# A change to a kernel

A Trainium2 kernel in Tile. Each change is traced through the code before it is run; then its result is given, and at the end why.

## The inputs

From the reference program:

~~~python
D_MODEL = 1024
BATCH = 1
SEQ = 256
DEPTH = 2
DEC_BATCH = 1
DEC_SEQ = 512
PAST_LEN = 128
N_HEADS = 8
N_KV_HEADS = 2
HEAD_DIM = 128
GROUP = N_HEADS // N_KV_HEADS
ATTN_W = N_HEADS * HEAD_DIM
KV_W = N_KV_HEADS * HEAD_DIM
Q_BLOCK = 128
ROPE_THETA = 10000.0
ROPE_AXIS_DIM = HEAD_DIM // 2
GRID_W = 64
D_CONV = 1024
CONV_K = 31
N_BRANCH = 2
D_FF = -(-8 * D_MODEL // (3 * 256)) * 256
EPS = 1e-6
D_IN = ATTN_W + 2 * KV_W + 2 * D_CONV + N_BRANCH * D_MODEL
kernel_name = "hybrid_conv_axial_gqa_encoder"
_drawn_inputs = setup_inputs
def setup_inputs(seed: int = 0) -> dict:
    key = jax.random.key(seed)
    ks = jax.random.split(key, 20)
    f32 = jnp.float32
    def nrm(k, shape, scale):
        return jax.random.normal(k, shape, f32) * scale
    def gain(k, shape):
        return 1.0 + 0.02 * jax.random.normal(k, shape, f32)
    return {
        "x_prompt": nrm(ks[0], (BATCH, SEQ, D_MODEL), 1.0),
        "x_sample": nrm(ks[1], (DEC_BATCH, DEC_SEQ, D_MODEL), 1.0),
        "g_mix": gain(ks[2], (DEPTH, D_MODEL)),
        "w_in": nrm(ks[3], (DEPTH, D_MODEL, D_IN), D_MODEL ** -0.5),
        "g_q": gain(ks[4], (DEPTH, HEAD_DIM)),
        "g_k": gain(ks[5], (DEPTH, HEAD_DIM)),
        "w_dw": nrm(ks[6], (DEPTH, CONV_K, D_CONV), CONV_K ** -0.5),
        "b_dw": nrm(ks[7], (DEPTH, D_CONV), 0.02),
        "ln_g": gain(ks[8], (DEPTH, D_CONV)),
        "ln_b": nrm(ks[9], (DEPTH, D_CONV), 0.02),
        "w_pw": nrm(ks[10], (DEPTH, D_CONV, D_MODEL), D_CONV ** -0.5),
        "b_gate": nrm(ks[11], (DEPTH, N_BRANCH * D_MODEL), 0.02),
        "w_out": nrm(ks[12], (DEPTH, D_MODEL, D_MODEL), D_MODEL ** -0.5),
        "g_ffn": gain(ks[13], (DEPTH, D_MODEL)),
        "w_gu": nrm(ks[14], (DEPTH, D_MODEL, 2 * D_FF), D_MODEL ** -0.5),
        "w_down": nrm(ks[15], (DEPTH, D_FF, D_MODEL), D_FF ** -0.5),
        "g_final": gain(ks[16], (D_MODEL,)),
    }
def setup_inputs(seed=0):
    import zlib
    import numpy as np
    out = dict(_drawn_inputs(seed))
    spreads = {}
    factors = {'g_mix': 4.723,
     'g_q': 8.0,
     'g_k': 8.0,
     'b_dw': 2.964,
     'ln_g': 4.964,
     'ln_b': 5.701,
     'b_gate': 8.0,
     'g_ffn': 2.757,
     'g_final': 2.861}
    for name, (base, spread) in spreads.items():
        noise = np.random.default_rng([zlib.crc32(name.encode()), seed]).standard_normal(out[name].shape)
        drawn = base * np.exp(spread * noise) if base else spread * noise
        out[name] = __import__('jax').numpy.asarray(drawn.astype(out[name].dtype))
    for name, factor in factors.items():
        out[name] = (out[name] * factor).astype(out[name].dtype)
    return out
~~~

## The kernel

This version passes the check below. Parts that the changes do not touch are left out, as marked.

~~~python
import heapq
from collections import deque
from contextlib import ExitStack
import numpy as np
import concourse.bacc as bacc
import concourse.bass as bass
import concourse.tile as tile
from concourse import mybir
from concourse.bass_utils import run_bass_kernel_spmd
from concourse.masks import make_identity
F32 = mybir.dt.float32
F32R = mybir.dt.float32r
BF16 = mybir.dt.bfloat16
AF = mybir.ActivationFunctionType
ALU = mybir.AluOpType
AX = mybir.AxisListType
P = 128
D = 1024
KC = D // P
NP, NS = 256, 512
T = NP + NS
NT = T // P
L = 2
H, KV, HD = 8, 2, 128
GROUP = H // KV
CK = 31
PAD = CK // 2
DFF = 2816
NFF = DFF // P
EPS = 1e-6
GRID_W = 64
THETA = 10000.0
SPLITS = ((0, NP), (NP, NS))
LAST = ((0, 512), (512, 256))
HN = T // 2
HALVES = ((0, HN), (HN, HN))
KH = KC // 2
ZP = PAD + NP + PAD + NS + PAD
ZOFF = (PAD, PAD + NP + PAD)
CONV_N = ZP - 2 * PAD
V_GMIX, V_GFFN, V_GFIN, V_BDW, V_LNG, V_LNB, V_BGATE, V_WDW = 0, 8, 16, 24, 32, 40, 48, 64
VEC = V_WDW + CK * KC
W_QB, W_KB, W_VB = 0, H * HD, H * HD + KV * HD
W_U = W_VB + KV * HD
class Clock:
    def __init__(self):
        self.now = 0.0
        self.heap = []
        self.seq = 0
        self.dve = 0.0
        self.chains = [deque() for _ in range(3)]
        self.turn = 0
        self.waiting = deque()
        self.pump = lambda: None
    def at(self, dt, fn):
        heapq.heappush(self.heap, (self.now + dt, self.seq, fn))
        self.seq += 1
    def later(self, dt, fn):
        once = Once(fn)
        self.at(dt, once)
        return once
    def tick(self):
        while self.heap and self.heap[0][0] <= self.now:
            heapq.heappop(self.heap)[2]()
        while self.dve < self.now + TAP_AHEAD and self.tap():
            pass
        self.pump()
    def tap(self):
        for c in self.chains[:2]:
            if not c and self.waiting:
                c.extend(self.waiting.popleft())
        n = len(self.chains)
        for i in range(n):
            c = self.chains[(self.turn + i) % n]
            if c:
                self.turn = (self.turn + i + 1) % n
                c.popleft()()
                return True
        return False
    def left(self):
        return sum(len(c) for c in self.chains) + sum(len(c) for c in self.waiting)
    def force(self, y):
        while (y.normed is None or y.normed.fn is not None) and (self.heap or self.left()):
            if not self.tap():
                t, _, fn = heapq.heappop(self.heap)
                self.now = max(self.now, t)
                fn()
    def drain(self):
        while self.heap or self.left():
            while self.heap:
                t, _, fn = heapq.heappop(self.heap)
                self.now = max(self.now, t)
                fn()
            while self.tap():
                pass
    def vector(self, us):
        self.dve = max(self.dve, self.now) + us
class Vector:
    def __init__(self, engine, clock):
        self.engine, self.clock = engine, clock
    def spend(self, n):
        while n > 30:
            self.engine.memset(self.scratch[:, :min(150, n)], 0.0)
            n -= 190
    def __getattr__(self, name):
        f = getattr(self.engine, name)
        def call(out, *args, **kw):
            n = 1
            for d in (args[0].shape if name == "tensor_reduce" else out.shape)[1:]:
                n *= d
            self.clock.vector(n / 960.0 + (TAP_MORE if n == CONV_N else 0.13))
            r = f(out, *args, **kw)
            if name == "scalar_tensor_tensor" and n > 700:
                self.spend(300)
            elif name == "tensor_tensor" and all(bass.MemoryType.PSUM not in str(a.tensor.__class__) + str(getattr(a.tensor, "space", "")) + str(getattr(a, "space", "")) for a in args[:2]):
                self.spend(int(0.45 * n))
            return r
        return call
class Once:
    def __init__(self, fn):
        self.fn = fn
    def __call__(self):
        fn, self.fn = self.fn, None
        if fn is not None:
            fn()
# ... lines 126 to 128 left out
    def need(self, p):
        pass
def trunk(tc, x_in, x_tok, w_a, w_qkv, w_pw, w_out, w_gu, w_down, vecs, gqk, rope, y_out):
# ... lines 132 to 135 left out
        def __getattr__(self, name):
            f = getattr(nc.gpsimd, name)
            def call(out, *args, **kw):
                r = f(out, *args, **kw)
                n = 1
                for d in out.shape[1:]:
                    n *= d
                if name == "tensor_tensor" and n > 200:
                    nc.gpsimd.memset(Pool.scratch[:, :min(90, int(0.1 * n))], 0.0)
                return r
            return call
    pool_ = Pool()
    with ExitStack() as ctx:
        cst = ctx.enter_context(tc.tile_pool(name="cst", bufs=1))
        vector.scratch = cst.tile([P, 150], F32, name="scrv")
        Pool.scratch = cst.tile([P, 90], F32, name="scrp")
        wpool = ctx.enter_context(tc.tile_pool(name="wpool", bufs=1))
        upool = ctx.enter_context(tc.tile_pool(name="upool", bufs=1))
        spool = ctx.enter_context(tc.tile_pool(name="spool", bufs=1))
        psum = ctx.enter_context(tc.tile_pool(name="psum", bufs=1, space=bass.MemoryType.PSUM))
        dram = ctx.enter_context(tc.tile_pool(name="dram", bufs=1, space=bass.MemoryType.DRAM))
        m_dram = [[dram.tile([P, T], F32, name=f"m_dram{l}_{j}") for j in range(KC)] for l in range(L)]
        g_dram = [[dram.tile([P, T], F32, name=f"g_dram{l}_{j}") for j in range(KC)] for l in range(L)]
        x_dram = [dram.tile([P, T], F32, name=f"x_dram{j}") for j in range(KC)]
        def UC(name, dtype=F32):
            return upool.tile([P, CONV_N], dtype, name=name, tag="U", bufs=N_U)
        def U(name, dtype=F32):
            return UC(name, dtype)[:, :T]
        def Z(name, n=ZP, dtype=F32):
            return wpool.tile([P, n], dtype, name=name, tag="z", bufs=N_Z)
        def HT(name, dtype=F32, n=512):
            return upool.tile([P, n], dtype, name=name, tag="H", bufs=N_H)
        def XP(name, shape=(P, D), dtype=F32):
            return wpool.tile(list(shape), dtype, name=name, tag="xp", bufs=N_XP)
        def X(name, j):
            return XP(name)[:, :T] if j < N_XP else U(name)
        def PS(name):
            return psum.tile([P, 512], F32, name=name, tag="s", bufs=8)
        def S(name, n):
            return spool.tile([P, n], F32, name=name, tag="small", bufs=24)
        def vcol(l, base, j):
            return vec[:, l * VEC + base + j: l * VEC + base + j + 1]
        def mm(out, lhsT, rhs, start, stop, us=None):
            nc.tensor.matmul(out, lhsT, rhs, start=start, stop=stop)
            clock.now += us or out.shape[-1] / 2400.0
        def turn(out, in_):
            nc.tensor.transpose(out, in_, ident)
            clock.now += 0.109
        def act(out, in_, func=AF.Copy, **kw):
            nc.scalar.activation(out, in_, func, **kw)
        def sub_lo(engine, lo, x, hi):
            engine.tensor_tensor(lo, x, hi.bitcast(F32), op=ALU.subtract)
        def rsqrt(out, in_, scale, eps):
            pool_.tensor_scalar(in_, in_, scale, eps, op0=ALU.mult, op1=ALU.add)
            pool_.tensor_tensor(out, in_, nhalf[:, :in_.shape[-1]], op=ALU.pow)
        class Stage:
            def __init__(self, name, src):
                self.name, self.src, self.tile, self.last = name, src, None, None
            def load(self):
                self.tile = wpool.tile([P, 1024], F32, name="st_" + self.name, tag="w", bufs=N_W)
                nc.sync.dma_start(self.tile, self.src)
        class Unit:
            size = 2
            def __init__(self, name, stages):
                self.name, self.stages, self.out, self.live = name, stages, None, False
                for stage in stages:
                    stage.last = self
            def make(self, engines):
                hi = wpool.tile([P, 1024], F32R, name="hi_" + self.name, tag="w", bufs=N_W)
                lo = wpool.tile([P, 1024], F32R, name="lo_" + self.name, tag="w", bufs=N_W)
                stage = self.stages[0].tile
                act(hi, stage)
                n = 1024 // len(engines)
                for i, e in enumerate(engines):
                    sl = slice(i * n, (i + 1) * n)
                    sub_lo(e, lo[:, sl], stage[:, sl], hi[:, sl])
                self.out = (hi, lo)
        class Quarter(Unit):
            size = 1
            def __init__(self, name, quad, m):
                super().__init__(f"{name}m{m}", [stage for stage in quad.stages if stage])
                self.quad, self.m = quad, m
            def make(self, engines):
                src = self.quad.operand(self.m)
                both = wpool.tile([P, 1024], F32R, name="wq_" + self.name, tag="w", bufs=N_W)
                hi, lo = both[:, :512], both[:, 512:]
                act(hi, src)
                sub_lo(engines[0], lo, src, hi)
                self.out = (hi, lo)
        class Quad:
            def __init__(self, name, stages, cut):
                self.name, self.stages, self.cut, self.sums = name, stages, cut, {}
            def total(self, i):
                if i not in self.sums:
                    b = lambda r, c: self.cut(self.stages, r, c)
                    x, z = {1: lambda: (b(1, 2), b(1, 1)), 2: lambda: (b(2, 2), self.total(1)),
                            3: lambda: (b(2, 2), b(1, 2)), 4: lambda: (b(2, 1), self.total(2))}[i]()
                    t = HT(f"T{i}_{self.name}")
                    vector.tensor_tensor(t, x, z, op=ALU.subtract)
                    self.sums[i] = t
                return self.sums[i]
            def operand(self, m):
                return {1: lambda: self.cut(self.stages, 1, 1), 2: lambda: self.cut(self.stages, 2, 1),
                        3: lambda: self.cut(self.stages, 2, 2), 4: lambda: self.total(4), 5: lambda: self.total(1),
                        6: lambda: self.total(2), 7: lambda: self.total(3)}[m]()
        class Weights:
            def __init__(self):
                self.all, self.stages = [], []
                self.loaded, self.staged, self.ready, self.live, self.next = 0, 0, 0, 0, 0.0
            def add(self, name, srcs):
                new = []
                for i, src in enumerate(srcs):
                    stage = Stage(f"{name}_{i}", src)
                    self.stages.append(stage)
                    new.append(Unit(f"{name}_{i}", [stage]))
                self.all.extend(new)
                return new
            def add_quads(self, name, pairs, cut, order):
                quads = []
                for i, srcs in enumerate(pairs):
                    stages = [Stage(f"{name}_{2 * i + j}", src) if src is not None else None for j, src in enumerate(srcs)]
                    self.stages.extend(stage for stage in stages if stage)
                    quads.append(Quad(f"{name}_{i}", stages, cut))
                new = [Quarter(f"{name}_{e}", quads[e], m) for m, e in order]
                self.all.extend(new)
                return new
            def load(self):
                ahead = self.live <= N_WH - 2 and self.ready < len(self.all) and self.all[self.ready].size == 1
                if self.loaded < len(self.stages) and self.staged < N_WS + 2 * ahead:
                    self.stages[self.loaded].load()
                    self.loaded += 1
                    self.staged += 1
                    return True
                return False
            def here(self, w):
                return all(stage.tile is not None for stage in w.stages)
            def split(self, engines=(pool_,)):
                w = self.all[self.ready]
                while not self.here(w):
                    assert self.load()
                assert self.live + w.size + max(self.staged, N_WS) <= N_W
                self.live += w.size
                w.live = True
                w.make(engines)
                self.staged -= sum(stage.last is w for stage in w.stages)
                self.ready += 1
                self.next = max(self.next, clock.now + W_STEP[w.size - 1])
            def pump(self):
                while self.load():
                    pass
                if self.ready < len(self.all) and clock.now >= self.next:
                    w = self.all[self.ready]
                    if self.here(w) and self.live + w.size + max(self.staged, N_WS) <= N_W:
                        self.split()
            def get(self, w):
                while w.out is None:
                    self.split()
                return w.out
            def free(self, w):
                if w.live:
                    w.live = False
                    self.live -= w.size
        class Handle:
            def __init__(self, srcs):
                self.srcs = srcs
            def __getitem__(self, i):
                return weights.get(self.srcs[i])
            def free(self, *idx):
                for i in idx or range(len(self.srcs)):
                    weights.free(self.srcs[i])
        class Stream:
            def __init__(self):
                self.blocks, self.index = [], {}
                self.n, self.gen, self.ws, self.work = 0, None, None, 0.0
            def add(self, keys, name, srcs, body):
                self.put(keys, weights.add(name, srcs), body)
            def put(self, keys, units, body):
                for key in keys:
                    self.index[key] = len(self.blocks)
                self.blocks.append((Handle(units), body))
# ... lines 316 to 331 left out
            def run(self, end, stop=None):
                while self.work < end:
                    if stop is not None and self.done(stop):
                        return
                    if not self.step():
                        return
            def done(self, key):
                i = self.index[key]
                return self.n > i + 1 or (self.n == i + 1 and self.gen is None)
            def until(self, key):
                while not self.done(key):
                    self.step()
# ... lines 344 to 346 left out
        PASSES = ((0, 0), (0, 1), (1, 0))
        class Wide:
            def __init__(self, name):
                self.name, self.t = name, {}
            def cols(self, k, b, s):
                n = SPLITS[s][1]
                if s not in self.t:
                    self.t[s] = [wpool.tile([P, KC * n], F32R, name=f"{self.name}{v}{s}", tag=f"Q{s}", bufs=2)
                                 for v in "hl"]
                return self.t[s][b][:, k * n:(k + 1) * n]
            def cut(self, k, b, i):
                s, e = (0, i) if i < 2 else (1, i - 2)
                return self.cols(k, b, s)[:, e * P:(e + 1) * P]
        class Chunks(list):
            def cols(self, k, b, s):
                t0, n = HALVES[s]
                return self[k][b][:, t0:t0 + n]
        class Seven:
            ROOM = (("Q1", KC * 512), ("Q1", KC * 512), ("Q0", KC * 256), ("Q0", KC * 256))
            def __init__(self, name):
                self.name, self.piece, self.free, self.n = name, {}, [], 0
            def cols(self, m, k, b):
                if (m, k, b) not in self.piece:
                    if not self.free:
                        if self.n < len(self.ROOM):
                            tag, n = self.ROOM[self.n]
                            t = wpool.tile([P, n], F32R, name=f"{self.name}_{self.n}", tag=tag, bufs=2)
                        else:
                            t, n = U(f"{self.name}_{self.n}", F32R), T
                        self.n += 1
                        self.free = [t[:, i * HN:(i + 1) * HN] for i in range(n // HN)]
                    self.piece[m, k, b] = self.free.pop(0)
                return self.piece[m, k, b]
# ... lines 380 to 399 left out
        def proj_a(w, hT, s, name, parts=SPLITS):
            t0, n = parts[s]
            ps = PS(name)
            per = 4 if s == 0 else 2
            for k in range(KC):
                for p, (a, b) in enumerate(PASSES):
                    mm(ps[:, :n], w[a][:, k * P:(k + 1) * P], hT.cols(k, b, s),
                       k == 0 and p == 0, k == KC - 1 and p == 2)
                if k % per == per - 1 and k < KC - 1:
                    yield
            yield
            return ps
        def proj_two(ws, hT, s, names, parts=SPLITS):
            t0, n = parts[s]
            ps = [PS(name) for name in names]
            for k in range(KC):
                for w, o in zip(ws, ps):
                    for p, (a, b) in enumerate(PASSES):
                        mm(o[:, :n], w[a][:, k * P:(k + 1) * P], hT.cols(k, b, s),
                           k == 0 and p == 0, k == KC - 1 and p == 2)
                if k % 2 and k < KC - 1:
                    yield
            yield
            return ps
        def proj_b(ws, hT, i, name):
            ps = PS(name)
            for k in range(KC):
                wk = slice((k % 4) * 256, (k % 4 + 1) * 256)
                for p, (a, b) in enumerate(PASSES):
                    mm(ps[:, :256], hT.cut(k, b, i), ws[k // 4][a][:, wk],
                       k == 0 and p == 0, k == KC - 1 and p == 2)
                if k == 3:
                    yield
            yield
            return ps
        class Norm:
            def __init__(self, name, x, gain, parts, out, place=False, to=None, more=None, each=None, own=None):
                self.name, self.x, self.gain, self.parts, self.out = name, x, gain, parts, out
                self.place, self.to = place, to
                self.more = more or [[] for _ in parts]
                self.lows, self.each, self.own = [], each, own or {}
                self.ss = U(name + "ss")
                self.jobs = [[] for _ in parts]
# ... lines 443 to 468 left out
                def var():
                    ps = PS(f"{self.name}var{p}")
                    for i in range(m):
                        mm(ps[:, 2 * i:2 * i + 2], self.ss[:, t0 + i * P:t0 + (i + 1) * P], ones[:, 0:2], True, True, 0.1)
                    vector.tensor_copy(vs, ps[:, :2 * m].rearrange("p (i c) -> p i c", c=2)[:, :, 0])
                    rsqrt(vs, vs, 1.0, EPS)
                def spread():
                    vector.tensor_copy(rb.rearrange("p (i c) -> p i c", c=P),
                                       vs.rearrange("p (i c) -> p i c", c=1).broadcast_to([P, m, P]))
                def flip():
                    rstd.append(PS(f"{self.name}R{p}"))
                    for i in range(m):
                        turn(rstd[0][:, i * P:(i + 1) * P], rb[:, i * P:(i + 1) * P])
                def scale(i):
                    def f():
                        if i < KC:
                            j = i
                            t = (self.to(j, p) if self.to else self.x[j][:, t0:t0 + n] if self.place
                                 else HT(f"{self.name}t{j}_{p}")[:, :n])
                            vector.scalar_tensor_tensor(t, self.x[j][:, t0:t0 + n], self.gain(j), rstd[0][:, :n],
                                                        op0=ALU.mult, op1=ALU.mult)
                            last.append(self.out(j, p, t))
                        if i:
                            last[i - 1]()
                    return f
# ... lines 494 to 507 left out
            def need(self, p, more=None):
                jobs = self.jobs[p]
                for f in jobs if more is None else jobs[:len(jobs) - len(self.more[p]) + more]:
                    f()
                self.low()
            def low(self):
                for f in self.lows:
                    f()
                self.lows.clear()
        def split_into(y, which, name):
            def out(j, p, t):
                if getattr(y, which) is None:
                    setattr(y, which, Wide(name))
                h = getattr(y, which)
                act(h.cols(j, 0, p), t)
                return lambda: sub_lo(pool_ if j % 4 in LO_POOL[p] else vector, h.cols(j, 1, p), t, h.cols(j, 0, p))
            return out
        def layer_blocks(l):
# ... lines 526 to 534 left out
            def tables():
                y.tabs = []
                gqk_sb = HT(nm("gqk"))
                rope_sb = XP(nm("rope"), (P, 2, 512))
                nc.sync.dma_start(gqk_sb, gqk)
                nc.sync.dma_start(rope_sb, rope.rearrange("a p c -> p a c"))
                clock.at(3.0, lambda: table_products(gqk_sb, rope_sb))
# ... lines 542 to 556 left out
            def rope_body(w, name, done):
                def body(ws):
                    tab = y.tabs[w]
                    ss = S(f"{name}ss", 2 * NT)
                    rr = spool.tile([P, 2 * NT], F32, name=name + "r", tag="srq", bufs=4)
                    holders = [U(f"{name}r{i}") for i in range(2)]
                    outs, pre = {}, []
                    def rotate(i, ps):
# ... lines 565 to 568 left out
                        junk = spool.tile([P, HD], BF16, name=f"{name}junk{i}", tag="jk", bufs=2)
# ... lines 570 to 579 left out
                        def rest():
                            for f in range(2):
                                pool_.tensor_tensor(t5[:, :, :, f], r5[:, :, :, 1 - f],
                                                        s5[:, :, :, f].broadcast_to([P, 2, 2, 32]), op=ALU.mult)
                            pool_.tensor_tensor(dst, dst, t2, op=ALU.add)
                        pre.append(clock.later(0.5, rest))
                    def norms():
                        rsqrt(rr, ss, 1.0 if w == 0 else 1.0 / HD, (HD if w == 0 else 1) * EPS)
                    def scale_k():
                        for i in range(NT):
                            for h in range(2):
                                dst = holders[i // 3][:, (i % 3) * 256 + h * HD:(i % 3) * 256 + (h + 1) * HD]
                                act(dst, dst, AF.Copy, scale=rr[:, 2 * i + h:2 * i + h + 1])
# ... lines 593 to 622 left out
            def set_k(outs, rr, f):
                y.k, y.k_flip = outs, f
            def set_q(g):
                def done(outs, rr, f):
                    y.q[g], y.srq[g] = (outs, f), rr
                return done
            def v_body(ws):
                y.v = [(U(nm(f"vhi{h}"), F32R), U(nm(f"vlo{h}"), F32R)) for h in range(KV)]
                for i in range(NT):
                    y.norm.need(0 if i < 2 else 1)
                    ps = yield from proj_b(ws, y.hT, i, nm(f"v{i}"))
                    sl = slice(i * P, (i + 1) * P)
                    for h in range(KV):
                        act(y.v[h][0][:, sl], ps[:, h * HD:(h + 1) * HD])
                    for h in range(KV):
                        sub_lo(vector, y.v[h][1][:, sl], ps[:, h * HD:(h + 1) * HD], y.v[h][0][:, sl])
            def conv(j, z):
                wcol = lambda k: vcol(l, V_WDW, k * KC + j)
                def first():
                    y.y[j] = UC(nm(f"y{j}"))
                    vector.tensor_scalar(y.y[j], z[:, :CONV_N], wcol(0), vcol(l, V_BDW, j), op0=ALU.mult, op1=ALU.add)
                def tap(k):
                    def f():
                        vector.scalar_tensor_tensor(y.y[j], z[:, k:k + CONV_N], wcol(k), y.y[j],
                                                    op0=ALU.mult, op1=ALU.add)
                    return f
                def last():
                    y.z_live -= 1
                    tap(CK - 1)()
                    clock.at(1.5, add)
                def add():
                    if y.ysum is None:
                        y.ysum = XP(nm("ysum"))[:, :CONV_N]
                        pool_.tensor_copy(y.ysum, y.y[j])
                    else:
                        engine = vector if y.convs == KC - 1 else pool_
                        engine.tensor_tensor(y.ysum, y.ysum, y.y[j], op=ALU.add)
                    y.convs += 1
                    if y.convs == KC:
                        clock.at(LN_AFTER, lambda: channel_norm(y))
# ... lines 663 to 687 left out
                def gate():
                    for s, (t0, n) in enumerate(SPLITS):
                        zz = z[:, ZOFF[s]:ZOFF[s] + n]
                        vector.tensor_tensor(zz, zz, sg[:, t0:t0 + n], op=ALU.mult)
                    conv(j, z)
                def sig(dt):
                    act(sg, sg, AF.Sigmoid)
                    clock.at(dt, gate)
                y.sig.append((True, sig))
            def ag_body(*js):
                def body(ws):
                    parts = [{} for _ in js]
                    for s in range(2):
                        for e, j in enumerate(js):
                            yield from ag_half(j, ws, 2 * e, s, parts[e])
                            if len(js) > 1:
                                flush(y)
                return body
# ... lines 706 to 716 left out
                    def sig(dt):
                        act(sg, sg, AF.Sigmoid, bias=vcol(l, V_BGATE, idx))
                        y.gated.add(idx)
                        if idx >= KC:
                            clock.at(dt, lambda: nc.sync.dma_start(g_dram[l][idx - KC], sg))
# ... lines 722 to 740 left out
                def gate():
                    for s, ps in pcs:
                        b0, b = SPLITS[s]
                        vector.tensor_tensor(gj[:, b0:b0 + b], ps[:, :b], gj[:, b0:b0 + b], op=ALU.mult)
                    vector.tensor_tensor(mj[:, sl], mj[:, sl], gj[:, sl], op=ALU.add)
                    if t0 == 0:
                        y.mT.append((U(nm(f"mThi{j}"), F32R), U(nm(f"mTlo{j}"), F32R)))
                    hi, lo = y.mT[-1]
                    act(hi[:, sl], mj[:, sl])
                    y.gates.append(clock.later(0.8, lambda: sub_lo(vector, lo[:, sl], mj[:, sl], hi[:, sl])))
# ... lines 751 to 785 left out
                def to(j, p):
                    k, half = j % KH, j // KH
                    if (k, p) not in raw:
                        raw[k, p] = U(nm(f"hr{k}_{p}"))
                    return raw[k, p][:, half * HN:(half + 1) * HN]
                def cut(m, k, t, engine):
                    hi, lo = y.h2.cols(m, k, 0), y.h2.cols(m, k, 1)
                    act(hi, t)
                    return lambda: sub_lo(engine, lo, t, hi)
                def out(j, p, t):
                    k = j % KH
                    return cut(1 if j < KH else 2, k, t, pool_ if j % 2 else vector)
                def part(k):
                    return tot[k][:, (k % 2) * HN:(k % 2 + 1) * HN]
                gain = lambda j: vcol(l, V_GFFN, j)
                second = slice(HN, T)
                def a22(k):
                    if (k // 2, 1) not in raw:
                        raw[k // 2, 1] = U(nm(f"hr{k // 2}_1"))
                    return raw[k // 2, 1][:, (k % 2) * HN:(k % 2 + 1) * HN]
                def before(j):
                    k = j % KH
                    if j < KH:
                        if k % 2 == 0:
                            tot[k] = tot[k + 1] = Z(nm(f"hs{k}"))
                        act(part(k), y.xs[j][:, second], AF.Copy, scale=gain(j))
                    else:
                        vector.scalar_tensor_tensor(part(k), y.xs[j][:, second], gain(j), part(k),
                                                    op0=ALU.mult, op1=ALU.add)
                def low(m, k, t, engine):
                    norm.low()
                    norm.lows.append(cut(m, k, t, engine))
                def total(k):
                    def f(r):
                        vector.tensor_tensor(part(k), part(k), r, op=ALU.mult)
                        low(5, k, part(k), vector if k % 2 else pool_)
                    return f
# ... lines 823 to 866 left out
            def gu_cut(stages, r, c):
                return stages[c - 1].tile[:, (r - 1) * 512:r * 512]
            def gu_body(order, chain, *cs):
                first, second = slice(0, HN), slice(HN, T)
                def ready(m):
                    if m in (1, 2):
                        y.norm2.need(0)
                    else:
                        y.norm2.need(1, {5: 0, 6: KH, 7: 2 * KH, 3: 3 * KH}.get(m, 4 * KH))
                def add(out, ps):
                    vector.tensor_tensor(out, ps, out, op=ALU.add)
                def times(c, sl, up):
                    vector.tensor_tensor(y.silu[c][:, sl], up, y.silu[c][:, sl], op=ALU.mult)
                def silu(c, sl):
                    act(y.silu[c][:, sl], y.silu[c][:, sl], AF.Silu)
# ... lines 882 to 927 left out
                        def rest():
                            times(c, second, y.up.pop(c)[:, second])
                            finish(c)
                        clock.at(0.6, rest)
                def finish(c):
                    g = y.acts[c] = y.silu.pop(c)
                    if c in y.after:
                        y.after.pop(c)()
                    if c >= PLAIN:
                        def parts():
                            hi, lo = y.acts[c] = U(nm(f"acthi{c}"), F32R), U(nm(f"actlo{c}"), F32R)
                            act(hi, g)
                            clock.at(1.0, lambda: sub_lo(vector, lo, g, hi))
                        clock.at(A_SPLIT[c - PLAIN], parts)
                def body(ws):
                    yield from seven(ws, order, chain, y.h2, ready, nm(f"f{cs[0]}"), done_one if len(cs) == 1 else done_two)
                return body
            def down_cut(stages, r, c):
                return stages[r - 1].tile[:, (c - 1) * 512:c * 512]
            def down7(c0):
# ... lines 948 to 951 left out
                def operand(m, e):
                    a, b = (y.acts.get(c) for c in pairs[e])
                    if m in (1, 2, 4):
                        return {1: lambda: half(a, 0), 2: lambda: half(b, 0), 4: lambda: half(b, 1)}[m]()
                    s = half(y.dsum[c0], e)
                    d, x, z, op = {7: lambda: (s, half(a, 0), half(a, 1), ALU.subtract),
                                   6: lambda: (s, half(b, 1), s, ALU.subtract),
                                   5: lambda: (half(a, 0), half(a, 0), s, ALU.add),
                                   3: lambda: (s, half(b, 0), s, ALU.subtract)}[m]()
                    vector.tensor_tensor(d, x, z, op=op)
                    return d
                def prepare(m):
                    jobs[m] = []
                    if m == 7:
                        y.dsum[c0] = Z(nm(f"dS{c0}"))[:, :T]
                    src[m] = [operand(m, e) for e in range(2)]
                    def high():
                        ops[m] = U(nm(f"dh{c0}_{m}"), F32R), U(nm(f"dl{c0}_{m}"), F32R)
                        for e, x in enumerate(src[m]):
                            hi, lo = (half(t, e) for t in ops[m])
                            act(hi, x)
                            jobs[m].append(clock.later(D_LOW + 0.5 * e, lambda x=x, hi=hi, lo=lo: sub_lo(vector, lo, x, hi)))
                    jobs[m].append(clock.later(0.0 if m in (1, 2, 4) else D_HIGH, high))
                def done(m, j, bank):
                    for r, c in {1: ((0, 0),), 2: ((0, 0),), 7: ((1, 1), (1, 0)), 5: ((1, 1),), 6: ((1, 0),),
                                 4: ((1, 0),), 3: ((0, 1),)}[m]:
                        x = half(y.xs[j + c * KH], r)
                        vector.tensor_tensor(x, bank, x, op=ALU.add)
                def then(b):
                    after = list(BURSTS[b]) if b < len(BURSTS) else []
                    if tail and b == 3:
                        return
                    if tail and b == 2:
                        after.append(3)
                    for i, m in enumerate(after):
                        clock.at(D_AT + D_EACH * i + (D_TAIL if i == 2 else 0.0), lambda m=m: prepare(m))
# ... lines 988 to 1015 left out
                def first():
                    for i, m in enumerate(BURSTS[0]):
                        clock.at(D_EACH * i, lambda m=m: prepare(m))
# ... lines 1019 to 1057 left out
            def give(j, p, t):
                t0, n = LAST[p]
                nc.sync.dma_start(y_out[j, :, t0:t0 + n], t)
                return lambda: None
            def add_gu(*cs):
                ms, chain = (ORDER, CHAIN) if len(cs) == 1 else (ORDER_TWO, CHAIN_TWO)
                order = [(m, e) for m in ms for e in range(len(cs))]
                units = weights.add_quads(nm(f"wgu{cs[0]}"), [[w_gu[l, b + c] for b in (0, NFF)] for c in cs],
                                          gu_cut, order)
                stream.put([(l, f"gu:{c}") for c in cs], units, gu_body(order, chain, *cs))
            def add_down7(c0):
                part = down7(c0)
                def put(b):
                    order = [(m, e) for m in BURSTS[b] for e in range(2)]
                    pairs = [[w_down[l, c0 + 2 * e + i] if i or b < 3 else None for i in range(2)] for e in range(2)]
                    units = weights.add_quads(nm(f"wd{c0}{'abcd'[b]}"), pairs, down_cut, order)
                    stream.put([(l, f"down:{c0}:{b}")], units, part(b))
                return [lambda b=b: put(b) for b in range(len(BURSTS))]
            def add_down(*cs):
                stream.add([(l, f"down:{c}") for c in cs], nm(f"wd{cs[0]}"), [w_down[l, c + e] for c in cs for e in range(2)],
                           down_body(*cs))
# ... lines 1079 to 1090 left out
        def sigmoids(y):
            for i, (_, f) in enumerate(y.sig):
                f(SIG_FIRST + SIG_EACH * i)
            y.sig.clear()
        def flush(y):
            if len(y.sig) >= SIG_MAX or (any(ag for ag, _ in y.sig) and clock.left() < SIG_LEFT):
                sigmoids(y)
        def attention(y):
            l, nm = y.l, y.nm
            probs, pairs, jobs, outs = {}, {}, {}, []
            def unit(n):
                h, t = divmod(n, NT)
                return h, t, (0 if t < 2 else 1), nm(f"h{h}t{t}")
# ... lines 1104 to 1122 left out
                def exp():
                    act(sm[:, 1:2], sm[:, 0:1], AF.Copy, scale=r)
                    act(p32[:, :nk], sc[:, :nk], AF.Exp, scale=r, bias=sm[:, 1:2], accum_out=sm[:, 2:3])
# ... lines 1126 to 1169 left out
                def out():
                    vector.tensor_tensor(mh, av[:, :256], y.sga[h][:, ts], op=ALU.mult)
                    nc.sync.dma_start(m_dram[l][h][:, ts], mh)
                    if t == 4:
                        y.m_done += 1
# ... lines 1175 to 1177 left out
            def fill():
                goal[0] += FILL_US / 2
                if not stream.done((l, FILL[-1])):
                    stream.run(goal[0], (l, FILL[-1]))
# ... lines 1182 to 1184 left out
                        y.late = clock.now + 8.0
                        y.h_free = 2
                        split_z(y)
                elif y.m_done:
                    goal[0] = max(goal[0] + (LATE_US - FILL_US) / 2, stream.work)
                    stream.run(goal[0], (l, f"pw:{min(y.m_done, PW_MAX) - 1}"))
            NU = H * NT
            for n in range(NU + VLAG):
                if n < NU:
                    scores(n)
                if n >= VLAG and (n - VLAG) % 2 == 0:
                    values((n - VLAG) // 2)
                if n < NU and n % NT == 3 and n // NT % 2 == 0:
                    y.q[n // NT // 2][1][1]()
                fill()
                if 1 <= n <= NU:
                    flip(n - 1)
                if clock.now >= y.late:
                    flush(y)
                fill()
            for f in outs:
                f()
        YO = (0, ZOFF[1] - PAD)
        def channel_norm(y):
            l, nm, ys = y.l, y.nm, y.y
            chain = clock.chains[2]
            mean, rstd, sqs, adds = [], [], [], []
            y.normed = Once(lambda: None)
            def means():
                for s, (t0, n) in enumerate(SPLITS):
                    ps = PS(nm(f"mean{s}"))
                    mm(ps[:, :n], ones, y.ysum[:, YO[s]:YO[s] + n], True, True, 4 * n / 2400.0)
                    mean.append(ps)
                chain.extend(centre(j) for j in range(KC))
            def centre(j):
                def square():
                    while len(adds) > 1:
                        adds.pop(0)()
                    sq = Z(nm(f"sq{j}"))
                    act(sq[:, :CONV_N], ys[j], AF.Square)
                    sqs.append(sq)
                    adds.append(clock.later(1.0, add))
                def add():
                    if j:
                        a, b = sqs[0][:, :CONV_N], sqs.pop()[:, :CONV_N]
                        vector.tensor_tensor(a, a, b, op=ALU.add)
                    if j == KC - 1:
                        clock.at(VAR_AFTER, variance)
                def f():
                    for s, (t0, n) in enumerate(SPLITS):
                        sl = slice(YO[s], YO[s] + n)
                        vector.tensor_tensor(ys[j][:, sl], ys[j][:, sl], mean[s][:, :n], op=ALU.subtract)
                    clock.at(0.5, square)
                return f
            def variance():
                var = PS(nm("var"))
                for i in range(NT):
                    o = YO[0] + i * P if i < 2 else YO[1] + (i - 2) * P
                    mm(var[:, 2 * i:2 * i + 2], sqs[0][:, o:o + P], ones[:, 0:2], True, True, 0.1)
                vs = S(nm("vs"), NT)
                vector.tensor_copy(vs, var[:, :2 * NT].rearrange("p (i c) -> p i c", c=2)[:, :, 0])
                rsqrt(vs, vs, 1.0, EPS)
                rb = Z(nm("rb"))[:, :T]
                def spread():
                    vector.tensor_copy(rb.rearrange("p (i c) -> p i c", c=P),
                                       vs.rearrange("p (i c) -> p i c", c=1).broadcast_to([P, NT, P]))
                    clock.at(2.0, flip)
                def flip():
                    for s, (t0, n) in enumerate(SPLITS):
                        ps = PS(nm(f"rstd{s}"))
                        for i in range(n // P):
                            turn(ps[:, i * P:(i + 1) * P], rb[:, t0 + i * P:t0 + (i + 1) * P])
                        rstd.append(ps)
                    chain.extend(scale(j) for j in range(KC))
                clock.at(RSTD_AFTER, spread)
            def scale(j):
                def f():
                    for s, (t0, n) in enumerate(SPLITS):
                        sl = slice(YO[s], YO[s] + n)
                        vector.tensor_tensor(ys[j][:, sl], ys[j][:, sl], rstd[s][:, :n], op=ALU.mult)
                    if j in SILU_AT:
                        clock.at(0.5, lambda: silus(j))
                return f
            def silus(j1):
                split_z(y)
                for j in range(y.silus, j1 + 1):
                    act(ys[j], ys[j], AF.Silu, scale=vcol(l, V_LNG, j), bias=vcol(l, V_LNB, j))
                    y.silus += 1
                    split_z(y)
                if y.silus == KC:
                    y.normed()
            means()
        def split_z(y):
            def part(j, s):
                n = SPLITS[s][1]
                src = y.y[j][:, YO[s]:YO[s] + n]
                hi, lo = y.zT.cols(j, 0, s), y.zT.cols(j, 1, s)
                act(hi, src)
                sub_lo(pool_ if j % 2 else vector, lo, src, hi)
            while y.h_free > 0 and y.split < y.silus:
                part(y.split, 0)
                y.split += 1
            if y.h_free > 1 and y.split == KC and not y.zs:
                for j in range(KC):
                    y.zs.append(clock.later(ZS_AT + ZS_STEP * j, lambda j=j: part(j, 1)))
        layers = [layer_blocks(l) for l in range(L)]
        vec = cst.tile([P, L * VEC], F32, name="vec")
        xt = [XP(f"xt{i}") for i in range(NT)]
        def load_x(*tiles):
            for i in tiles:
                nc.sync.dma_start(xt[i], x_tok[i])
        load_x(0)
        nc.sync.dma_start(vec[:, :V_WDW], vecs[:, :V_WDW])
        load_x(1)
        weights.load()
        load_x(2)
        weights.load()
        load_x(3)
        weights.load()
        load_x(4)
        weights.load()
        load_x(5)
        nc.sync.dma_start(vec[:, V_WDW:], vecs[:, V_WDW:])
        ident = cst.tile([P, P], F32, name="ident")
        make_identity(nc, ident)
        ones = cst.tile([P, P], F32, name="ones")
        pool_.memset(ones, 1.0 / D)
        nhalf = cst.tile([P, 16], F32, name="nhalf")
        pool_.memset(nhalf, -0.5)
        y = layers[0]
        y.norm, y.hT = Ready(), Wide("L0_h1")
        ss, rs = S("x_ss", NT), S("x_rs", NT)
        def normed(i):
            c = slice(i, i + 1)
            junk = HT(f"xsq{i}", BF16, n=1024)
            act(junk, xt[i], AF.Square, accum_out=ss[:, c])
            rsqrt(rs[:, c], ss[:, c], 1.0 / D, EPS)
            vector.tensor_scalar(xt[i], xt[i], rs[:, c], None, op0=ALU.mult)
        def turned(ps, s, j, tiles):
            t0, n = SPLITS[s]
            for e in range(512 // n):
                for i in tiles:
                    o = e * n + i * P
                    turn(ps[:, o:o + P], xt[t0 // P + i][:, (j + e) * P:(j + e + 1) * P])
        def taken(ps, s, j):
            n = SPLITS[s][1]
            es = range(512 // n)
            for e in es:
                act(y.hT.cols(j + e, 0, s), ps[:, e * n:(e + 1) * n], scale=vcol(0, V_GMIX, j + e))
            for e in es:
                vector.scalar_tensor_tensor(y.hT.cols(j + e, 1, s), ps[:, e * n:(e + 1) * n], vcol(0, V_GMIX, j + e),
                                            y.hT.cols(j + e, 0, s).bitcast(F32), op0=ALU.mult, op1=ALU.subtract)
        weights.next = 1e9
        normed(0)
        normed(1)
        weights.split((vector, pool_))
        banks = {j: PS(f"xT0_{j}") for j in range(0, KC, 2)}
        for i in range(2):
            for j, ps in banks.items():
                turned(ps, 0, j, (i,))
        for j, ps in banks.items():
            taken(ps, 0, j)
        weights.split((vector, pool_))
        normed(2)
        normed(3)
        stream.step()
        stream.step()
        weights.split((vector, pool_))
        stream.step()
        normed(4)
        stream.step()
        weights.split((vector, pool_))
        stream.step()
        normed(5)
        stream.step()
        stream.step()
        for j in range(KC):
            ps = PS(f"xT1_{j}")
            turned(ps, 1, j, range(4))
            taken(ps, 1, j)
            if j == 3:
                stream.step()
        weights.next = 0.0
        for y in layers:
            clock.at(TABLES_AT if y.l else 1.0, y.tables)
            for b in FILL[:BEFORE]:
                stream.until((y.l, b))
                flush(y)
            attention(y)
            stream.until((y.l, f"down:{NFF - 2}"))
        clock.drain()
FILL = ["ag2", "k", "q:0", "gl:0", "ag:4", "ag:2", "ag:3", "gl:8", "v", "gl:9", "gl:1", "q:1", "ag:5", "ag:6",
        "gl:10", "gl:2", "q:2", "ag:7", "gl:3", "gl:14", "gl:12", "gl:4", "gl:11", "q:3", "gl:5", "gl:13", "gl:7",
        "gl:15", "gl:6"]
SILU_AT = (5, 7)
BURSTS = ((1, 7), (6, 4), (5, 2), (3,))
D_FIRST = (4.0, 6.0)
D_AT = 0.5
D_EACH = 2.5
D_TAIL = 2.0
D_HIGH = 0.7
D_LOW = 0.8
A_SPLIT = (15.0, 1.5)
ORDER, CHAIN = (1, 7, 6, 4, 5, 2, 3), {6: 1, 5: 1, 3: 1, 4: 7}
ORDER_TWO, CHAIN_TWO = (1, 2, 5, 6, 7, 3, 4), {6: 1, 7: 1, 4: 1, 3: 5}
TWO_AG = (1,)
SUMS_AT = 5.2
BEFORE = 7
SIG_MAX = 3
SIG_LEFT = 25
FILL_US = 6.3
LATE_US = 3.7
PW_MAX = 10
PW_START = 3.0
ZS_AT = 2.3
ZS_STEP = 0.6
VLAG = 4
PLAIN = 20
LN_AFTER = 5.2
VAR_AFTER = 4.0
RSTD_AFTER = 5.4
TABLES_AT = 16.0
TAP_AHEAD = 1.0
TAP_MORE = 0.13
W_STEP = (0.9, 2.9)
A_EXP = 2.2
A_REC = (4.5, 2.5)
A_SCALE = (4.9, 4.0)
PT_LO = 1.4
M_AT = 2.5
SIG_FIRST = 0.3
SIG_EACH = 0.65
K_SCALE = 5.0
K_FLIP = 21.0
Q_FLIP = 13.0
LO_POOL = ((1,), (1, 3))
ADD_POOL = (1, 3, 5)
N_ACC = 0.8
N_STEPS = ((1.2, 1.0), (2.8, 0.8), (3.4, 1.0), (3.5, 1.2))
N_EACH = (0.5, 0.8)
N_OWN = (0.5, 0.45)
N_Z = 3
N_H = 6
N_U = 24
N_W = 12
N_WS = 4
N_WH = 8
N_XP = 6
def _rope_tables():
    half = HD // 4
    inv = (THETA ** (-np.arange(half, dtype=np.float64) / half)).astype(np.float32)
    pos = np.arange(NS)
    row = (pos // GRID_W).astype(np.float32)
    col = (pos % GRID_W).astype(np.float32)
    ang = np.stack([row[:, None] * inv, col[:, None] * inv], axis=1)
    cos = np.cos(ang.astype(np.float64)).astype(np.float32)
    sin = np.sin(ang.astype(np.float64)).astype(np.float32)
    c = np.stack([cos, cos], axis=2).reshape(NS, HD)
    s = np.stack([-sin, sin], axis=2).reshape(NS, HD)
    out = np.stack([c, s])
    return np.ascontiguousarray(out.reshape(2, NS // P, P, HD).transpose(0, 2, 1, 3).reshape(2, P, -1))
def _tile_a(w):
    l, k, n = w.shape
    return w.reshape(l, k // P, P, n // P, P).transpose(0, 3, 2, 1, 4).reshape(l, n // P, P, k)
def _tile_b(w, n):
    l, k, m = w.shape
    kk = 1024 // n
    w = w.reshape(l, k // (kk * P), kk, P, m // n, n)
    return w.transpose(0, 4, 1, 3, 2, 5).reshape(l, m // n, k // (kk * P), P, kk * n)
def _feat(v):
    l, n = v.shape
    return v.reshape(l, n // P, P).transpose(2, 0, 1)
def _layout(i):
    i = {k: np.asarray(v) for k, v in i.items()}
    x = np.concatenate([i["x_prompt"][0], i["x_sample"][0]], axis=0)
    w_in = i["w_in"]
    w_qkv = _tile_b(np.concatenate([w_in[:, :, W_KB:W_U], w_in[:, :, :W_KB]], axis=2), 256)
    wdw = i["w_dw"].reshape(L, CK, KC, P).transpose(3, 0, 1, 2).reshape(P, L, CK * KC)
    gfin = np.broadcast_to(i["g_final"], (L, D))
    vecs = np.concatenate([_feat(i["g_mix"]), _feat(i["g_ffn"]), _feat(gfin), _feat(i["b_dw"]), _feat(i["ln_g"]),
                           _feat(i["ln_b"]), _feat(i["b_gate"]), wdw], axis=2).reshape(P, L * VEC)
    gqk = np.stack([i["g_q"], i["g_k"]], axis=1).reshape(1, L * 2 * HD)
    return {
        "x_in": x.reshape(T, KC, P).transpose(1, 2, 0),
        "x_tok": x.reshape(NT, P, D),
        "w_a": _tile_a(w_in[:, :, W_U:]),
        "w_qkv": w_qkv,
        "w_pw": _tile_a(i["w_pw"]),
        "w_out": _tile_a(i["w_out"]),
        "w_gu": _tile_a(i["w_gu"]),
        "w_down": i["w_down"].reshape(L, NFF, P, D),
        "vecs": vecs,
        "gqk": np.broadcast_to(gqk, (P, gqk.shape[1])),
        "rope": _rope_tables(),
    }
def kernel(**inputs):
    arrays = {k: np.ascontiguousarray(v) for k, v in _layout(inputs).items()}
    nc = bacc.Bacc("TRN2", target_bir_lowering=False, num_devices=1, dynamic_dma_scratch_size=2048)
    args = {k: nc.dram_tensor(k, a.shape, mybir.dt.from_np(a.dtype), kind="ExternalInput").ap()
            for k, a in arrays.items()}
    y_out = nc.dram_tensor("y_out", (KC, P, T), F32, kind="ExternalOutput").ap()
    with tile.TileContext(nc) as tc, tc.manual_schedule():
        trunk(tc, y_out=y_out, **args)
    r = run_bass_kernel_spmd(nc, [arrays], core_ids=[0])
    y = r.results[0]["y_out"].reshape(D, T).T
    return np.ascontiguousarray(y[None, :NP]), np.ascontiguousarray(y[None, NP:])
~~~

## The check

Each version is built for the chip and then run in the instruction-level simulator with its race detector on. The run must end, and the outputs must be finite and agree with the reference within bounds. A version can fail by a data race, a semaphore race, a deadlock, NaN or inf, wrong values, a read of memory that it has not written, or a refusal by the build. The simulator fills memory that was never written with NaN and refuses most reads of bytes that still belong to an earlier tile. Tile gives a tile its slot at its first write; tiles of one tag take their slots in the order in which the code first writes them, while other ready work may be reordered; a deadlock over slots is found when the kernel is built.

## Change 1, to the kernel above

~~~diff
--- before.py
+++ after.py
@@ -1389,10 +1389,10 @@
 ORDER_TWO, CHAIN_TWO = (1, 2, 5, 6, 7, 3, 4), {6: 1, 7: 1, 4: 1, 3: 5}
 TWO_AG = (1,)
 SUMS_AT = 5.2
-BEFORE = 7
+BEFORE = 6
 SIG_MAX = 3
 SIG_LEFT = 25
-FILL_US = 6.3
+FILL_US = 6.6
 LATE_US = 3.7
 PW_MAX = 10
 PW_START = 3.0
~~~

### Trace

1. Hunk, line by line.
   - `BEFORE = 7` becomes `BEFORE = 6`. `FILL[:BEFORE]` loses its seventh entry, `ag:3`, in both layers.
   - `FILL_US = 6.3` becomes `6.6`. `fill` adds half of it to `goal[0]` on each call.
   - No shape, tag, buffer count, operand or semaphore line changes. What moves is program order, and with it the first writes of tags `U`, `z`, `s` and `w`.

2. Prefix. The old loop ran `ag2, k, q:0, gl:0, ag:4, ag:2, ag:3` before `attention(y)`. The new one stops after `ag:2`. Is an operand of `scores(0)` lost? `k` and `q:0` are at indices 1 and 2, so both blocks still precede attention. `ag:3` supplies only a convolution chain through `conv(j, z)`. This closes for keys and queries.

3. Block costs from `mm`, which adds columns/2400 µs.
   - A `gl` block is 24 products over 256 + 512 columns: 7.68 µs.
   - An `ag` block makes two such projections: 15.36 µs.
   - `v` is six `proj_b` calls of 24 × 256/2400: 15.36 µs.

   `step` is left out, so equating `work` with this time is an estimate.

4. First deadline: `values` starts at `n >= VLAG`, that is n = 4, after eight `fill` calls.
   - Before the change: `gl:8` + `v` = 23.04 µs against 25.2, so `v` was normally complete.
   - After it: `ag:3` + `gl:8` + `v` = 38.40 µs against 26.4.
   - `v` starts at 23.04 and advances 1.28 per yield, so the goal is passed at 26.88. Tile 0 has been copied by then and tile 1 is half projected.

   Can `values(0)` read `y.v[h][0][:, 128:256]` too early? By pace alone, yes. Whether `values` first completes the `v` block is in lines left out. `until` exists for exactly that purpose, but the printed lines show no call there. This stays open as the principal risk.

5. Later query deadlines.
   - `q:1` is used from n = 12: 69.12 needed, 79.2 allowed.
   - `q:2` at n = 24: 130.56 against 158.4.
   - `q:3` at n = 36: 199.68 against 237.6.

   The blocks themselves arrive. The explicit call `y.q[n // NT // 2][1][1]()` comes at n = 3, 15, 27 and 39, after those blocks. The handling of the first flip is left out; the stream deadline closes.

6. Gates. `out` reads `y.sga[h][:, ts]`.
   - For head 2, values begin at n = 16: 115.2 needed, 105.6 allowed, where the old pace gave 99.84 against 100.8.
   - For head 3 at n = 22: 153.6 against 145.2.

   Does pace alone guarantee the gate? It does not, in the new order. Even a finished projection leaves its sigmoid in `y.sig`, run later by `flush`; `y.gated.add(idx)` records completion, which indicates a readiness test rather than reliance on pace. The consumer of that set is not printed, so this is partial evidence.

7. Convolution slots. Could later `ag:3` hold one of three `z` slots for ever? Its taps enter the clock queues, and `last` decrements `y.z_live`. `tick` drains queues as time advances; `force` and `drain` can execute remaining taps. The relative order of `ag:3`, `gl:8` and `v` is unchanged within FILL. `ag_half` admission is left out; no cycle follows from the printed order.

8. Weights and PSUM. `Weights.pump` splits only while `live + size + max(staged, N_WS) <= N_W`, and `Handle.free` returns units. Moving a block leaves unit order intact. `PS` keeps eight bank-sized slots; Tile derives dependencies from accesses, so moved matmuls and evacuations carry new waits. No manual semaphore depends on either constant.

9. Completion of convolution. `add` schedules `channel_norm` only when `y.convs == KC`, so starting `ag:3` later delays the count and skips no contribution. In `fill`, the filling arm runs until `FILL[-1]` is done. The total rises to about 238 µs after the prefix, met near n = 36 of 52 iterations. Later `pw` consumers still get their run.

10. Weighing. The riskiest access is the read of `y.v` at n = 4. No printed line closes it: `until` could, but its use inside `values` is unseen. The printed dispatch is demand-capable (`get`, `until`, `force`, `Once`, `y.gated`), and the constants act as pacing estimates elsewhere. Without a demand there, an unwritten read would come first. The forecast leans to a pass, with that reservation.

Verdict before the run: it passes the check (chance of passing: 59 in 100).

### Result

The version read memory that it had not written, or went out of bounds.

~~~text
RuntimeError: Attempt to read data for sbuf tensor L0_vhi0_1944 (id: 164) accessed memory that's uninitialized
~~~

## Trying a fix

Step 4 already found this fault. `L0_vhi0_1944` is layer 0's `y.v[0][0]`; 1944 is the name's suffix. At n = 4 the pace reaches 26.4 of the 38.40 µs that `v` needs, so `BEFORE = 6` exposes the read. Before `values`, `v` must be demanded; gates behind pace, as in step 6, get the same.

~~~diff
--- before.py
+++ after.py
@@ -1191,4 +1191,10 @@
             NU = H * NT
             for n in range(NU + VLAG):
+                if n >= VLAG and (n - VLAG) % 2 == 0:
+                    h = (n - VLAG) // NT
+                    stream.until((l, "v"))
+                    stream.until((l, f"gl:{h}"))
+                    if h not in y.gated:
+                        sigmoids(y)
                 if n < NU:
                     scores(n)
~~~

All six tiles of `v` are now projected before `values(0)`, and each head's gate is projected and passed through its sigmoid before that head's values. Both constants of the change stay. The demand sits before `scores(n)`, where an ordinary `fill` has just ended, and the block order is kept. The risk is tighter use of the `U`, `z` and `s` slots, since `ag:3` and `v` run in one burst, with admission lines left out. A pass is likely. Chance of passing: 77 in 100.

The patched version passed the check.

The run confirms that demanding `v` before `values(0)` cures the fault with both new constants kept; it was not run on a chip. No run tested the gate demand alone, and whether it is needed rests on left-out lines. It gives up pacing where the stream lags. "`ag:3` and `v` run in one burst" is false: by n = 4 `ag:3` and `gl:8` are done, and only the rest of `v` is forced. By the estimate of step 3, moving `ag:3` behind `v` in `FILL` would bring `v` back to 23.04 against 26.4; this was not run.

## Why change 1 failed

The deciding rule comes from the check: a read must follow its write. In the code the read was issued before its producing copy, so Tile has no earlier write to wait for. Before the change, only the pacing margin protected these lines: `v` ended at 23.04 against 25.2. A chip would likely multiply stale SBUF contents; not run.

The trace in hindsight. Step 4 found the place and its numbers recount correctly. Step 10 then discounted it: "The printed dispatch is demand-capable". `get` supplies weights, `force` waits for the channel norm, and the printed `until` calls serve the prefix and the end of the layer. In the printed loop only the paced `fill` advanced the stream ahead of `values`.

Step 6 shows how tight the old pacing was: head 2's gate had 99.84 against 100.8. The same count gives 138.24 against 138.6 for head 3's. Margins of 0.96 and 0.36 µs are thin for "pacing estimates", although `y.gated` may be tested in left-out lines. The late gates remain a possible second fault that no run showed: the patched version demands them together with `v`. Step 8's dependency claim cannot help a read issued before its write.

To carry over. When a change moves a block into work issued by a time budget, add up the block costs ahead of each consumer's first call and compare with the budget by then. A shortfall in what that call reads is a read before its write unless some line demands that block, or a later one in the same order, or holds the consumer back until it is done.
